# A change to a kernel

A Trainium2 kernel in raw Bass. Each change is traced through the code before it is run; then its result is given, and at the end why.

## The inputs

From the reference program:

~~~python
D_MODEL = 1024
BATCH = 1
SEQ = 128
DEPTH = 2
DEC_BATCH = 1
DEC_SEQ = 512
PAST_LEN = 128
GRID_W = 64
HEAD_DIM = 64
N_Q_HEADS = 8
N_KV_HEADS = 2
Q_PER_KV = N_Q_HEADS // N_KV_HEADS
ATTN_WIDTH = N_Q_HEADS * HEAD_DIM
KV_WIDTH = N_KV_HEADS * HEAD_DIM
WINDOW = 128
BLOCK = 128
ROPE_BASE = 10000.0
ROT_AXIS = HEAD_DIM // 2
SG_GROUPS = 8
SG_CHUNK = 128
SG_WIDTH = D_MODEL - ATTN_WIDTH
SG_GROUP_DIM = SG_WIDTH // SG_GROUPS
IN_WIDTH = ATTN_WIDTH + 2 * KV_WIDTH + 2 * SG_WIDTH
SPLITS = (ATTN_WIDTH, ATTN_WIDTH + KV_WIDTH, ATTN_WIDTH + 2 * KV_WIDTH,
          ATTN_WIDTH + 2 * KV_WIDTH + SG_WIDTH)
PEER_HEADS = 8
PEER_KEYS = 128
PEER_EXPERTS = PEER_KEYS * PEER_KEYS
PEER_QDIM = 256
PEER_HALF = PEER_QDIM // 2
PEER_TOPK = 16
TOKEN_BLOCK = 128
LN_EPS = 1e-5
NEG_INF = -1e30
DEEPNORM_ALPHA = (2.0 * DEPTH) ** 0.25
DEEPNORM_BETA = (8.0 * DEPTH) ** -0.25
kernel_name = 'hymba_gmlp_swa_peer_deepnorm_step'
_drawn_inputs = setup_inputs
def setup_inputs(seed: int = 0) -> dict:
    key = jax.random.key(seed)
    ks = jax.random.split(key, 32)
    f32 = jnp.float32
    nrm = lambda k, shape, s: (jax.random.normal(k, shape, f32) * s)
    D = D_MODEL
    return {
        'x_prompt': nrm(ks[0], (BATCH, SEQ, D), 1.0),
        'x_sample': nrm(ks[1], (DEC_BATCH, DEC_SEQ, D), 1.0),
        'cache_k': nrm(ks[2], (DEC_BATCH, DEPTH, PAST_LEN, N_KV_HEADS, HEAD_DIM), 1.0),
        'cache_v': nrm(ks[3], (DEC_BATCH, DEPTH, PAST_LEN, N_KV_HEADS, HEAD_DIM), 1.0),
        'c': nrm(ks[4], (DEC_BATCH, D), 1.0),
        'c_ctx': nrm(ks[5], (D,), 1.0),
        'w_mod': nrm(ks[6], (DEPTH, D, 6 * D), D ** -0.5),
        'b_mod': nrm(ks[7], (DEPTH, 6 * D), 0.02),
        'w_in': nrm(ks[8], (DEPTH, D, IN_WIDTH), D ** -0.5),
        'sg_ln_g': 1.0 + nrm(ks[9], (DEPTH, SG_WIDTH), 0.02),
        'sg_ln_b': nrm(ks[10], (DEPTH, SG_WIDTH), 0.02),
        'w_s': nrm(ks[11], (DEPTH, SG_GROUPS, SG_CHUNK, SG_CHUNK), SG_CHUNK ** -0.5),
        'b_s': nrm(ks[12], (DEPTH, SG_GROUPS, SG_CHUNK), 0.02),
        'attn_sink': nrm(ks[13], (DEPTH, N_Q_HEADS), 0.1),
        'w_o': nrm(ks[14], (DEPTH, D, D), D ** -0.5 * DEEPNORM_BETA),
        'ln1_g': 1.0 + nrm(ks[15], (DEPTH, D), 0.02),
        'ln1_b': nrm(ks[16], (DEPTH, D), 0.02),
        'peer_wq': nrm(ks[17], (DEPTH, D, PEER_HEADS * PEER_QDIM), D ** -0.5),
        'peer_k1': nrm(ks[18], (DEPTH, PEER_KEYS, PEER_HALF), PEER_HALF ** -0.5),
        'peer_k2': nrm(ks[19], (DEPTH, PEER_KEYS, PEER_HALF), PEER_HALF ** -0.5),
        'peer_u': nrm(ks[20], (DEPTH, PEER_EXPERTS, D), D ** -0.5),
        'peer_v': nrm(ks[21], (DEPTH, PEER_EXPERTS, D), DEEPNORM_BETA),
        'ln2_g': 1.0 + nrm(ks[22], (DEPTH, D), 0.02),
        'ln2_b': nrm(ks[23], (DEPTH, D), 0.02),
    }
def setup_inputs(seed=0):
    import zlib
    import numpy as np
    out = dict(_drawn_inputs(seed))
    spreads = {}
    factors = {'sg_ln_g': 4.285, 'sg_ln_b': 4.36, 'b_s': 4.445, 'attn_sink': 55.798}
    for name, (base, spread) in spreads.items():
        noise = np.random.default_rng([zlib.crc32(name.encode()), seed]).standard_normal(out[name].shape)
        drawn = base * np.exp(spread * noise) if base else spread * noise
        out[name] = __import__('jax').numpy.asarray(drawn.astype(out[name].dtype))
    for name, factor in factors.items():
        out[name] = (out[name] * factor).astype(out[name].dtype)
    return out
~~~

## The kernel

This version passes the check below. Parts that the changes do not touch are left out, as marked.

~~~python
from contextlib import ExitStack
import concourse.bass as bass
from concourse import mybir
F32 = mybir.dt.float32
U32 = mybir.dt.uint32
ALU = mybir.AluOpType
ACT = mybir.ActivationFunctionType
AX = mybir.AxisListType
P = 128
D = 1024
DC = D // P
DEPTH = 2
TILES = 5
# ... lines 14 to 18 left out
V_DENSE = [3, 4, 1]
# ... lines 20 to 25 left out
KEYS = 128
# ... lines 27 to 30 left out
ALPHA = (2.0 * DEPTH) ** 0.25
EPS = 1e-5
NEG = -8e30
# ... lines 34 to 39 stand in the diff
STEP = 2
QUAD = 4
SUB = 16
SUBS = len(V_DENSE) * P // SUB
ACT_SUBS = TOKENS // SUB
CHUNKS = P // QUAD
LAST = 4
# ... lines 47 to 65 left out
def u_order():
    order = []
    for b in range(KEYS):
# ... lines 69 to 73 left out
        if 100 <= b < 120:
            order.append(("g", 3, 12 + b - 100))
        if b == 121:
            order.append(("slT", 4))
    order += [("g", 4, q) for q in range(CHUNKS)]
    return order + [("slT", 1)] + [("g", 1, q) for q in range(CHUNKS)]
def dense_tail():
    order = [(b, t) for b in range(KEYS - LAST) for t in range(len(V_DENSE))]
    return order + [(b, t) for t in range(len(V_DENSE)) for b in range(KEYS - LAST, KEYS)]
ACC = ["P0", "P1", "P2", "P3", "T0", "T1"]
# ... lines 84 to 93 stand in the diff
            jobs += [(("in", g, n, t), banks[t]) for t in range(nt)]
# ... lines 95 to 100 stand in the diff
            jobs += [(("score", g, t, h), f"P{h % 4}") for h in range(AHEAD)]
            jobs.append((("gate", g, t), "V"))
            for h in range(HEADS):
                if h + AHEAD < HEADS:
                    jobs.append((("score", g, t, h + AHEAD), f"P{(h + AHEAD) % 4}"))
                jobs.append((("pT", g, t, h), f"T{h % 2}"))
                if h == 6:
                    jobs.append((("yT", g, t), "V"))
            if t + 1 < nt:
                jobs.append((("qT", g, t + 1), "V"))
            jobs.append((("attn", g, t), "O"))
        for t in range(nt):
# ... lines 113 to 135 stand in the diff
    return l * TILES + (tiles + 1)
def x_of(l, k):
    return x_at(l, FINISHED.index(k) + 1)
def row_at(l, phase, k, row):
    nth = l * len(GATHERED + [0, 2]) * SLOTS
    for ph, tile, lo, hi in ROWS:
        if (ph, tile) == (phase, k) and lo <= row < hi:
            break
# ... lines 144 to 150 stand in the diff
    acts_d = nc.dram_tensor("acts_d", (DEPTH, KEYS // 4, P, 4 * TOKENS), F32, kind="Internal").ap()
    gate_d = nc.dram_tensor("gate_d", (DEPTH, SUBS, P, KEYS * SUB), F32, kind="Internal").ap()
    tables = (peer_u.rearrange("l e d -> (l e) d"), peer_v.rearrange("l e d -> (l e) d"))
    v_blocks = peer_v.rearrange("l (b p) d -> l b p d", p=P)
    def chunks(w):
        return w.rearrange("l (c p) n -> l p c n", p=P)
    with ExitStack() as ctx:
        def sb(name, shape, dt=F32):
            return ctx.enter_context(nc.sbuf_tensor(name, shape, dt))
        def sem(name):
            return ctx.enter_context(nc.semaphore(name))
        x = sb("x", [P, TILES, D])
        h2 = sb("h2", [P, TILES, D])
        area = sb("area", [P, 6 * D])
        q_sb = area[:, 0:2048].rearrange("p (t n) -> p t n", t=4)
        su = area[:, 2048:4096].rearrange("p (t n) -> p t n", t=4)
# ... lines 167 to 173 stand in the diff
        sg_rows = late[:, 0:1024].rearrange("p (a n) -> p a n", a=2)
        wsT = late[:, 1024:2048].rearrange("p (s n) -> p s n", s=SGG)
# ... lines 176 to 181 stand in the diff
        dense_h2 = h2[:, 3:TILES, :].rearrange("p t n -> p (t n)")
        oh_a = dense_h2[:, 0:1024].rearrange("p (s t n) -> p s t n", s=2, t=QUAD)
        oh_b = dense_h2[:, 1024:2048].rearrange("p (s t n) -> p s t n", s=2, t=QUAD)
        act_in = dense_h2.rearrange("p (s b n) -> p s b n", s=2, b=4)
        gate_in = [hT[:, 0:6, :].rearrange("p c n -> p (c n)").rearrange("p (s e t) -> p s e t", s=SUBS, t=SUB),
                   area[:, 2048:5120].rearrange("p (s e t) -> p s e t", s=SUBS, t=SUB)]
        wexp_T = area[:, 5120:6144].rearrange("p (b n) -> p b n", b=4)
        wdot_T = hT[:, 6, :].rearrange("p (b n) -> p b n", b=4)
# ... lines 190 to 228 left out
            return dots[:, k, :].rearrange("p (h j) -> p h j", h=PH)
        tmp = sb("tmp", [P, 512])
# ... lines 231 to 237 stand in the diff
        rstd = sb("rstd", [P, 1])
        nr = sb("nr", [P, 3])
# ... lines 240 to 245 left out
        bank = {b: ctx.enter_context(nc.psum_tensor(b, [P, 512], F32))
                for b in ("P0", "P1", "P2", "P3", "T0", "T1", "O", "V")}
        full = {b: sem(f"full_{b}") for b in bank}
        emptied = {b: sem(f"emptied_{b}") for b in bank}
# ... lines 250 to 260 stand in the diff
        rows_in = sem("rows_in")
        row3_in = sem("row3_in")
# ... lines 263 to 288 left out
        y_out = sem("y_out")
        block = ctx.enter_context(nc.Block())
# ... lines 291 to 321 stand in the diff
                sp.dma_start(wsT[:], w_sT[l]).then_inc(layer_in, 16)
                sp.dma_start(bsT[:], b_sT[l]).then_inc(layer_in, 16)
                sp.dma_start(keys[:], keysT[l]).then_inc(layer_in, 16)
                sp.dma_start(sink[:], attn_sink[l].partition_broadcast(P)).then_inc(layer_in, 16)
                sp.dma_start(sg_rows[:, 0, :], sg_ln_g[l].partition_broadcast(P)).then_inc(layer_in, 16)
                sp.dma_start(sg_rows[:, 1, :], sg_ln_b[l].partition_broadcast(P)).then_inc(layer_in, 16)
                sp.dma_start(k_sb[:, 4, :], cache_k[0, l].rearrange("s a d -> s (a d)")).then_inc(layer_in, 16)
                sp.dma_start(v_sb[:, 4, 0:3:2, :], cache_v[0, l]).then_inc(layer_in, 16)
# ... lines 330 to 332 left out
                for gi, g in enumerate(GROUPS):
                    last = len(GROUPS[g]) - 1
                    plan = [("in", n, w_in, c0, w) for n, (c0, w) in enumerate(IN_COLS)]
                    plan += [("out", n, w_o, n * COLS, COLS) for n in range(2)]
                    plan += [("query", n, peer_wq, n * COLS, COLS) for n in range(4)]
# ... lines 338 to 343 stand in the diff
                        for q in range(4):
                            if len(ends) >= WR:
                                sp.wait_ge(*ends[len(ends) - WR])
                            elif l and len(ends) == WR - 1:
                                sp.wait_ge(full[BANK["acc", 2, 1]], full_at(("acc", 2, 1), l - 1))
                            elif l:
                                sp.wait_ge(v_done, l * V_DONE - WR + len(ends) + 2)
                            sp.dma_start(w_ring[:, slot % WR, :, 0:width],
                                         chunks(w)[l, :, 2 * q:2 * q + 2, c0:c0 + width]
# ... lines 353 to 360 left out
                    if g == "P":
                        sp.wait_ge(emptied[BANK["in", "P", 1, 0]], emptied_at(("in", "P", 1, 0), l))
# ... lines 363 to 365 left out
                sp.dma_start(row3[:, 0, :], mod_rows[l, 1, 3].partition_broadcast(P)).then_inc(row3_in, 16)
                sp.dma_start(row3[:, 1, :], ln2_g[l].partition_broadcast(P)).then_inc(row3_in, 16)
                sp.dma_start(row3[:, 2, :], ln2_b[l].partition_broadcast(P)).then_inc(row3_in, 16)
                for b in range(KEYS):
                    if b < WR:
                        sp.wait_ge(*ends[len(ends) - WR + b])
                    else:
                        sp.wait_ge(full[BANK["u", b - WR]], full_at(("u", b - WR), l))
# ... lines 374 to 384 left out
                for b in range(KEYS):
                    if b < WR:
                        sp.wait_ge(full[BANK["u", KEYS - WR + b]], full_at(("u", KEYS - WR + b), l))
# ... lines 388 to 391 left out
                    if b == 3:
                        sp.wait_ge(gelu_done, l * 3 + 1)
                        sp.dma_start(h2[:, 0, :], mod_rows[l, 0, 3].partition_broadcast(P)).then_inc(gateP_in, 16)
# ... lines 395 to 409 left out
            for k in FINISHED:
                sp.wait_ge(x_done, x_of(DEPTH - 1, k))
# ... lines 412 to 416 left out
            sp.wait_ge(state_out, 32 * DEPTH)
        @block.gpsimd
        def _(pool):
            pool.memset(ident[:], 0.0).then_inc(built, 1)
# ... lines 421 to 423 left out
            pool.affine_select(out=ident[:], in_=ident[:], compare_op=ALU.not_equal, fill=1.0, base=0,
                               pattern=[[-1, P]], channel_multiplier=1).then_inc(built, 1)
            pool.affine_select(out=mask[:, P:2 * P], in_=mask[:, P:2 * P], compare_op=ALU.is_ge, fill=NEG, base=0,
# ... lines 427 to 432 stand in the diff
                        pool.wait_ge(idx_ready, l * len(GATHERED) + k + 1)
                    for r in range(lo, hi):
                        b, uses = row_at(l, phase, k, r)
                        pool.wait_ge(row_used[b], uses + 1)
                        pool.indirect_dma_start(
                            out=ring[:, b, :], out_offset=None, in_=tables["uv".index(phase)],
                            in_offset=bass.IndirectOffsetOnAxis(ap=eidx[:, k, r:r + 1], axis=0),
                        ).then_inc(row_full[b], 16)
# ... lines 441 to 469 stand in the diff
                    pe.wait_ge(emptied[BANK[job]], emptied_at(job, l) - 1)
                    return bank[BANK[job]]
                def finish(mm, job):
# ... lines 473 to 478 stand in the diff
                    taken_slots[0] += 1
                    return s
                def project(kind, g, n, width):
                    nt = len(GROUPS[g])
                    for q in range(4):
                        w = w_ring[:, slot()]
                        for t in range(nt):
                            job = (kind, g, n, t)
                            out = begin(job) if q == 0 else bank[BANK[job]]
# ... lines 488 to 509 left out
                def tokens_T(g, t):
                    pe.wait_ge(h2_ready, l * TILES + (GROUPS[g][t] + 1))
                    for half in range(2):
                        job = ("hT", g, t, half)
                        out = begin(job)
                        for c in range(4):
                            at = (4 * half + c) * P
# ... lines 517 to 524 left out
                def attend(g, t):
# ... lines 526 to 556 left out
                    for h in range(HEADS):
# ... lines 558 to 567 left out
                        if h == 6:
                            taken(("gate", g, t))
                            job = ("yT", g, t)
                            out = begin(job)
                            for c in range(4):
                                mm = pe.transpose(out[:, c * P:(c + 1) * P], su[:, t, c * P:(c + 1) * P], ident[:])
                            finish(mm, job)
                    if t + 1 < len(GROUPS[g]):
                        queries(g, t + 1)
# ... lines 577 to 582 stand in the diff
                        job = ("xT", g, c)
                        out = begin(job)
                        for t, k in enumerate(tiles):
                            mm = pe.transpose(out[:, t * P:(t + 1) * P], x[:, k, c * P:(c + 1) * P], ident[:])
                        finish(mm, job)
                    taken(("xT", g, DC - 2))
                    taken(("xT", g, DC - 1))
                    for n, (_, width) in enumerate(IN_COLS):
                        project("in", g, n, width)
                    pe.wait_ge(layer_in, (l + 1) * (16 * 8))
                    if g == "S":
                        job = ("cT", g)
                        finish(pe.transpose(begin(job)[:, 0:P], k_sb[:, 4, :], ident[:]), job)
                        taken(job)
                    job = ("kT", g)
                    out = begin(job)
                    for t in range(nt):
                        taken(("in", g, 1, t))
# ... lines 601 to 606 stand in the diff
                    for t in range(nt):
                        taken(("yT", g, t))
                        taken(("attn", g, t))
# ... lines 610 to 615 stand in the diff
                    for n in range(4):
                        for q in range(4):
                            w = w_ring[:, slot()]
                            for j in range(4):
                                job = ("query", g, 4 * n + j)
                                out = begin(job) if q == 0 else bank[BANK[job]]
                                for c in (2 * q, 2 * q + 1):
                                    mm = pe.matmul(out[:, 0:nt * P], w[:, c % 2, j * P:(j + 1) * P], hT[:, c, 0:nt * P],
                                                   start=c == 0, stop=c == DC - 1)
                                if q == 3:
                                    finish(mm, job)
                            if q < 3:
                                mm.then_inc(w_used, 1)
                        for j in range(4):
                            job = ("keys", g, 4 * n + j)
                            out = begin(job)
                            taken(("query", g, 4 * n + j))
                            for t in range(nt):
# ... lines 634 to 639 stand in the diff
                    if job[0] == "u":
                        w = uv_ring[:, slot(), :]
                        for c in range(DC):
                            mm = pe.matmul(out[:, 0:TOKENS], w[:, c * P:(c + 1) * P], hT[:, c, TOKENS:2 * TOKENS],
                                           start=c == 0, stop=c == DC - 1)
                    elif job[0] == "slT":
                        pe.wait_ge(slots_ready, l * len(V_DENSE) + V_DENSE.index(k) + 1)
                        for i, src in enumerate((kept[0], kept[1], weights_of(1)) if k == 1 else (r1[:], r2[:], gsm[:, 3])):
                            mm = pe.transpose(out[:, i * P:(i + 1) * P], src.rearrange("p h j -> p (h j)"), ident[:])
# ... lines 649 to 659 left out
                for b, t in dense_tail():
# ... lines 661 to 666 left out
                    for half in range(2):
                        mm = pe.matmul(bank[ACC[2 * t + half]][:, :], w, uv_ring[:, held[b], half * 512:(half + 1) * 512],
                                       start=b == 0, stop=b == KEYS - 1)
                        if b == KEYS - 1:
                            finish(mm, ("acc", t, half))
                    if t == len(V_DENSE) - 1 and b < KEYS - 1:
# ... lines 673 to 691 stand in the diff
                                   ).then_inc(emptied[BANK[job]], 1)
                def attend(g, t):
# ... lines 694 to 698 left out
                    for h in range(HEADS + 2):
                        if h < HEADS:
# ... lines 701 to 704 left out
                            act.activation(exps[h % 4][:, 0:width], exps[h % 4][:, 0:width], ACT.Exp,
                                           bias=negmax[:, k % 2, h:h + 1], accum_out=rsum[:, k % 2, h:h + 1]
                                           ).then_inc(probs_done, 1)
                        if h > 1:
                            hh = h - 2
                            job = ("pT", g, t, hh)
                            act.activation(pT[:, hh // 4, 0:width // P, hh % 4 * P:(hh % 4 + 1) * P],
                                           ready(job)[:, 0:width].rearrange("p (i n) -> p i n", n=P), ACT.Copy
                                           ).then_inc(emptied[BANK[job]], 1)
                        if h == HEADS:
                            job = ("yT", g, t)
                            act.activation(hT[:, 4:8, t * P:(t + 1) * P],
                                           ready(job)[:, :].rearrange("p (c n) -> p c n", c=4), ACT.Copy
                                           ).then_inc(emptied[BANK[job]], 1)
# ... lines 719 to 721 left out
                    act.activation(hT[:, 0:4, t * P:(t + 1) * P],
                                   ready(job)[:, :].rearrange("p (c n) -> p c n", c=4), ACT.Copy
                                   ).then_inc(emptied[BANK[job]], 1)
# ... lines 725 to 728 left out
                def top_softmax(k):
                    act.wait_ge(top_ready, l * TILES + SEARCHED.index(k) + 1)
# ... lines 731 to 736 stand in the diff
                                       scale=mcol[:, l, 8 + c, gi:gi + 1],
                                       bias=mcol[:, l, c, gi:gi + 1]).then_inc(emptied[BANK[job]], 1)
                    for n, dst in ((2, su), (3, sv)):
                        for t in range(nt):
                            job = ("in", g, n, t)
                            act.activation(dst[:, t, :], ready(job)[:, :], ACT.Gelu_apprx_tanh
                                           ).then_inc(emptied[BANK[job]], 1)
                    if g == "S":
                        job = ("cT", g)
                        act.activation(kT[:, 4, :], ready(job)[:, 0:P], ACT.Copy).then_inc(emptied[BANK[job]], 1)
# ... lines 747 to 754 stand in the diff
                            act.activation(hT[:, 4 * half:4 * half + 4, t * P:(t + 1) * P],
                                           ready(job)[:, :].rearrange("p (c n) -> p c n", c=4), ACT.Copy
                                           ).then_inc(emptied[BANK[job]], 1)
                    if g == "S":
                        gelu_dots(0)
                    for j in range(2 * PH + 1):
                        if j < 2 * PH:
                            job = ("query", g, j)
                            act.activation(qh[:, j % 2, 0:nt * P], ready(job)[:, 0:nt * P], ACT.Copy
                                           ).then_inc(emptied[BANK[job]], 1)
                        if j:
                            job = ("keys", g, j - 1)
                            src = ready(job)
                            if g == "S":
                                act.activation(scores[:, :, j - 1, :], src[:, P:4 * P].rearrange("p (t n) -> p t n", n=P),
                                               ACT.Copy)
                            if j > 8:
# ... lines 772 to 777 stand in the diff
                    for b in range(2 * i, 2 * i + 2):
                        act.wait_ge(emptied[BANK["u", b]], emptied_at(("u", b), l))
                    act.dma_start(acts_d[l, i // 2, :, i % 2 * 2 * TOKENS:(i % 2 + 1) * 2 * TOKENS],
                                  act_st[:, i % 2].rearrange("p b n -> p (b n)")).then_inc(act_out[i % 2], 16)
                for job in u_order():
                    if job[0] == "u":
# ... lines 784 to 786 left out
                        act.activation(act_st[:, b // 2 % 2, b % 2, :], ready(job)[:, 0:TOKENS], ACT.Gelu_apprx_tanh
                                       ).then_inc(emptied[BANK[job]], 1)
# ... lines 789 to 798 left out
                    elif job[0] == "slT":
                        act.activation(slotT.rearrange("p a n -> p (a n)"), ready(job)[:, 0:3 * P], ACT.Copy
                                       ).then_inc(emptied[BANK[job]], 1)
                    else:
                        _, k, q = job
                        s, col = divmod(V_DENSE.index(k) * CHUNKS + q, SUB // QUAD)
                        if col == 0 and s >= 2:
                            act.wait_ge(gate_out[s % 2], l * 16 * (SUBS // 2) + 16 * (s // 2))
                        act.activation(gate_st[:, s % 2, :, col * QUAD:(col + 1) * QUAD],
                                       ready(job)[:, :].rearrange("p (t e) -> p e t", t=QUAD), ACT.Copy
                                       ).then_inc(emptied[BANK[job]], 1)
                        if col == SUB // QUAD - 1:
                            act.wait_ge(emptied[BANK["g", k, q - 1]], emptied_at(("g", k, q - 1), l))
                            act.wait_ge(emptied[BANK[job]], emptied_at(job, l))
# ... lines 813 to 816 left out
                for b in range(KEYS):
# ... lines 818 to 820 left out
                    act.activation(wdot_T[:, b % 4, :].rearrange("p (s t) -> p s t", t=SUB),
                                   gate_in[b // 8 % 2][:, ACT_SUBS:SUBS, b % 8, :], ACT.Copy).then_inc(wdot_ready, 1)
# ... lines 823 to 827 left out
        def _(dve):
            for b in bank:
                dve.sem_inc(emptied[b], 1)
# ... lines 831 to 847 stand in the diff
                    chain[0] += 1
                    ins.then_inc(vchain, 1)
                    dve.wait_ge(vchain, chain[0])
                def ready(job):
                    dve.wait_ge(full[BANK[job]], full_at(job, l))
                    return bank[BANK[job]]
# ... lines 854 to 859 stand in the diff
                        link(dve.bn_stats(stats[:, i, :], src[:, i * 512:(i + 1) * 512]))
                    link(dve.bn_aggr(mv[:], stats[:, 0:n, :]))
                    link(dve.tensor_scalar(nr[:, 0:1], mv[:, 1:2], EPS, None, ALU.add))
                    link(dve.tensor_scalar(nr[:, 1:2], nr[:, 0:1], -0.5, None, ALU.mult))
                    link(dve.tensor_single_scalar(guess[:], nr[:, 0:1].bitcast(U32), 1, ALU.logical_shift_right))
                    link(dve.tensor_scalar(rstd[:].bitcast(U32), guess[:], -1.0, float(0x5f3759df), ALU.mult, ALU.add))
                    for _ in range(3):
                        link(dve.scalar_tensor_tensor(nr[:, 2:3], rstd[:], nr[:, 1:2], rstd[:], ALU.mult, ALU.mult))
                        link(dve.scalar_tensor_tensor(rstd[:], nr[:, 2:3], 1.5, rstd[:], ALU.add, ALU.mult))
# ... lines 869 to 873 left out
                def finish_tile(k, total):
# ... lines 875 to 877 left out
                    dve.tensor_tensor(x[:, k, :], x[:, k, :], row3[:, 2, :], ALU.add).then_inc(x_done, 1)
# ... lines 879 to 887 left out
                def dot_rows(k, lo, hi):
                    for row in range(lo, hi):
                        b, uses = row_at(l, "u", k, row)
                        dve.wait_ge(row_full[b], (uses + 1) * 16)
                        dve.scalar_tensor_tensor(ring[:, b, :], ring[:, b, :], 1.0, h2[:, k, :], ALU.mult, ALU.mult,
                                                 accum_out=dots[:, k, row:row + 1]).then_inc(row_used[b], 1)
# ... lines 894 to 897 left out
                def add_rows(k, lo, hi):
                    for row in range(lo, hi):
                        b, uses = row_at(l, "v", k, row)
                        dve.wait_ge(row_full[b], (uses + 1) * 16)
                        if row:
                            before, old = row_at(l, "v", k, row - 1)
                            dve.wait_ge(row_used[before], old + 2)
                            dve.scalar_tensor_tensor(acc[k], ring[:, b, :], dots[:, k, row:row + 1], acc[k], ALU.mult,
                                                     ALU.add).then_inc(row_used[b], 1)
# ... lines 907 to 920 left out
                def first_tile_keys(g, j):
                    job = ("keys", g, j)
                    dve.wait_ge(emptied[BANK[job]], emptied_at(job, l))
# ... lines 924 to 963 left out
                def expert_numbers(k):
# ... lines 965 to 967 left out
                    dve.tensor_scalar(eidx[:, k, :].rearrange("p (h j) -> p h j", h=PH), number,
                                      float(l * EXPERTS), None, ALU.add).then_inc(idx_ready, 1)
# ... lines 970 to 998 left out
                def one_hots(k, q):
                    n = V_DENSE.index(k) * CHUNKS + q
                    if q == 0:
                        dve.wait_ge(emptied["O"], emptied_at(("slT", k), l))
                    if n >= 2:
                        pk, pq = divmod(n - 2, CHUNKS)
                        old = ("g", V_DENSE[pk], pq)
                        dve.wait_ge(full[BANK[old]], full_at(old, l))
# ... lines 1007 to 1067 left out
                def norm_sv(g, t):
                    job = ("in", g, 3, t)
                    dve.wait_ge(emptied[BANK[job]], emptied_at(job, l))
                    layer_norm_stats(sv[:, t, :], AW)
                    link(dve.tensor_tensor(sv[:, t, :], sv[:, t, :], sg_rows[:, 0, :], ALU.mult))
                    dve.tensor_tensor(sv[:, t, :], sv[:, t, :], sg_rows[:, 1, :], ALU.add).then_inc(sv_ready, 1)
# ... lines 1074 to 1106 left out
                def residual(g, n, t):
# ... lines 1108 to 1112 left out
                    link(dve.scalar_tensor_tensor(x[:, k, cols], x[:, k, cols], ALPHA, tmp[:], ALU.mult, ALU.add))
                def norm_modulate(g, t):
                    k = GROUPS[g][t]
                    layer_norm_stats(x[:, k, :], D)
                    link(dve.tensor_tensor(x[:, k, :], x[:, k, :], row5[:, LN1G, :], ALU.mult))
                    link(dve.tensor_tensor(x[:, k, :], x[:, k, :], row5[:, LN1B, :], ALU.add))
                    link(dve.tensor_tensor(h2[:, k, :], x[:, k, :], row5[:, SCALE2, :], ALU.mult))
                    dve.tensor_tensor(h2[:, k, :], h2[:, k, :], row5[:, SHIFT2, :], ALU.add).then_inc(h2_ready, 1)
                    dve.wait_ge(h2_ready, l * TILES + (k + 1))
# ... lines 1122 to 1132 stand in the diff
                    for t in range(nt):
                        norm_sv(g, t)
# ... lines 1135 to 1139 left out
                    for t in range(nt):
                        for n in range(2):
                            residual(g, n, t)
# ... lines 1143 to 1152 stand in the diff
                    dot_rows(1, 2 * i, 2 * i + 2)
                    choosing(3, i)
# ... lines 1155 to 1193 left out
def _constants():
# ... lines 1195 to 1204 left out
    both = both.reshape(2, 4, P, HD).transpose(2, 0, 1, 3).reshape(P, -1)
    return np.concatenate([both, np.tile(np.arange(KEYS, dtype=np.float32), (P, 1))], 1)
def kernel(**inputs):
# ... lines 1208 to 1210 left out
    a = {name: np.asarray(v) for name, v in inputs.items()}
    laid = {
# ... lines 1213 to 1219 stand in the diff
        "attn_sink": a["attn_sink"],
        "w_o": np.concatenate([a["w_o"][:, 0:AW].reshape(DEPTH, KV, HEADS // KV, HD, D).transpose(0, 2, 1, 3, 4)
                               .reshape(DEPTH, AW, D), a["w_o"][:, AW:]], 1), "ln1_g": a["ln1_g"], "ln1_b": a["ln1_b"],
# ... lines 1223 to 1225 left out
        "peer_uT": a["peer_u"].reshape(DEPTH, KEYS, P, DC, P).transpose(0, 1, 4, 3, 2).reshape(DEPTH, KEYS, P, D),
# ... lines 1227 to 1231 left out
    for name, v in laid.items():
        v = np.ascontiguousarray(v)
        arrays[f"in_{name}_dram"] = v
        args.append(nc.dram_tensor(f"in_{name}_dram", v.shape, mybir.dt.from_np(v.dtype), kind="ExternalInput").ap())
    for i, (shape, dtype) in enumerate(_OUTS):
        args.append(nc.dram_tensor(f"out_{i}_dram", shape, mybir.dt.from_np(np.dtype(dtype)),
                                   kind="ExternalOutput").ap())
# ... lines 1239 to 1241 left out
~~~

## The check

Each version is built for the chip and then run in the instruction-level simulator with its race detector on. The run must end, and the outputs must be finite and agree with the reference within bounds. A version can fail by a data race, a semaphore race, a deadlock, NaN or inf, wrong values, a read of memory that it has not written, or a refusal by the build. The simulator fills memory that was never written with NaN and refuses most reads of bytes that still belong to an earlier tile. The race detector takes semaphore waits and drains, with what follows from them, as order. Queue order serves between TensorE's matmuls and transposes, except in the row-tile case below; on another engine it does not order a compute instruction's write after an earlier compute instruction's read, whatever the distance. It also counts as data races, when nothing orders them, two engines on one PSUM bank and 32-partition quadrant, reads included; two matmuls from different row tiles of one tiling mode into one bank and quadrant; and two Pool instructions in which different Q7 cores both read or both write the same 16 partitions, the cores being counted from each operand's start partition. A wait on an engine's compute instruction covers its earlier compute instructions. Most reads of SBUF or PSUM bytes last written under another tensor's name are refused, padding included.

## Change 1, to the kernel above

~~~diff
--- before.py
+++ after.py
@@ -34,6 +34,7 @@
 LOWEST = -3.4e38
 WR = 8
 MR = 6
+MODS = DEPTH * 12
 GP = 8
 COLS = 512
 IN_COLS = [(0, 512), (512, 256), (768, 512), (1280, 512)]
@@ -84,10 +85,26 @@
 ROWS = [("u", 0, 0, SLOTS), ("v", 0, 0, PV_EARLY), ("u", 1, 0, SLOTS), ("v", 0, PV_EARLY, SLOTS), ("u", 2, 0, SLOTS),
         ("v", 2, 0, SLOTS)]
 FINISHED = [0, 2, 3, 4, 1]
-def plan_jobs():
+MOD_BANKS = ["O", "V"]
+def mod_at(point):
+    return {"begin": range(0, 4), "projected": range(4, 12), "summed": range(12, 14), ("query", 0): [14],
+            ("query", 1): [15], ("query", 2): [16], ("query", 3): [17], "end": range(18, MODS)}[point]
+def mod_of(i):
+    return divmod(i, 12)
+def mod_jobs(point):
+    order = []
+    for i in mod_at(point):
+        order.append(("mod", i))
+        if i and mod_of(i - 1)[1] < 4:
+            order.append(("modT", i - 1))
+    return order
+def plan_jobs(l):
     jobs = []
+    def modulation(point):
+        return [(job, MOD_BANKS[job[1] % 2]) for job in mod_jobs(point)] if l == 0 and g == "P" else []
     for g, tiles in GROUPS.items():
         nt = len(tiles)
+        jobs += modulation("begin")
         jobs += [(("xT", g, c), f"T{c % 2}") for c in range(DC)]
         for n in range(4):
             banks = ["P0", "P1", "P2", "P3"] if n % 2 else ["T0", "T1", "O", "V"]
@@ -95,6 +112,7 @@
         if g == "S":
             jobs.append((("cT", g), "T1"))
         jobs.append((("kT", g), "T0"))
+        jobs += modulation("projected")
         for t in range(nt):
             if t == 0:
                 jobs.append((("qT", g, t), "V"))
@@ -113,23 +131,26 @@
             jobs += [(("out", g, n, t), f"P{(2 * t + n) % 4}") for n in range(2)]
             if t:
                 jobs += [(("hT", g, t - 1, half), f"T{half}") for half in range(2)]
+        jobs += modulation("summed")
         jobs += [(("hT", g, nt - 1, half), f"T{half}") for half in range(2)]
         for n in range(4):
             for j in range(4):
                 jobs.append((("query", g, 4 * n + j), f"P{j}"))
             for j in range(4):
                 jobs.append((("keys", g, 4 * n + j), f"T{j % 2}"))
+            jobs += modulation(("query", n))
+        jobs += modulation("end")
     for job in u_order():
         jobs.append((job, {"u": f"P{job[1] % 4}", "slT": "O", "g": f"T{job[-1] % 2}"}[job[0]]))
     jobs += [(("acc", t, half), ACC[2 * t + half]) for t in range(len(V_DENSE)) for half in range(2)]
     return jobs
 BANK, NTH, TOTAL = {}, {}, {}
-for _job, _bank in plan_jobs():
-    TOTAL[_bank] = TOTAL.get(_bank, 0) + 1
-    BANK[_job], NTH[_job] = _bank, TOTAL[_bank]
-MOD_USES = DEPTH * 6
+for _l in range(DEPTH):
+    for _job, _bank in plan_jobs(_l):
+        TOTAL[_bank] = TOTAL.get(_bank, 0) + 1
+        BANK[_job], NTH[_l, _job] = _bank, TOTAL[_bank]
 def full_at(job, l):
-    return (MOD_USES if BANK[job][0] == "P" else 0) + l * TOTAL[BANK[job]] + NTH[job]
+    return NTH[l, job]
 def emptied_at(job, l):
     return full_at(job, l) + 1
 def x_at(l, tiles):
@@ -144,7 +165,7 @@
         nth += hi - lo
     nth += row - lo
     return nth % GP, nth // GP
-def build(nc, x_prompt, x_sample, cache_k, cache_v, cond, w_mod, b_col, b_mod, w_in, sg_ln_g, sg_ln_b,
+def build(nc, x_prompt, x_sample, cache_k, cache_v, cond, w_mod, b_mod, w_in, sg_ln_g, sg_ln_b,
           w_sT, b_sT, attn_sink, w_o, ln1_g, ln1_b, peer_wq, keysT, peer_u, peer_v, peer_uT, ln2_g, ln2_b, consts,
           y_prompt, y_sample, state_k, state_v):
     mod_rows = nc.dram_tensor("mod_rows", (DEPTH, 2, 4, D), F32, kind="Internal").ap()
@@ -167,7 +188,6 @@
         sv = area[:, 4096:6144].rearrange("p (t n) -> p t n", t=4)
         GATE1, LN1G, LN1B, SCALE2, SHIFT2 = range(5)
         row5 = area[:, 0:5120].rearrange("p (r n) -> p r n", r=5)
-        m_slots = area[:, :].rearrange("p (s c n) -> p s c n", s=MR, c=2)
         scores = area[:, :].rearrange("p (t j n) -> p t j n", t=3, j=2 * PH)
         row3 = sb("row3", [P, 3, D])
         late = sb("late", [P, 2 * D])
@@ -176,6 +196,9 @@
         act_st = late[:, 0:1024].rearrange("p (s b n) -> p s b n", s=2, b=2)
         ring = sb("ring", [P, GP, D])
         gate_st = area[:, 2048:6144].rearrange("p (s e t) -> p s e t", s=2, e=KEYS)
+        m_slots = ring[:, 0:MR, :].rearrange("p s (c n) -> p s c n", c=2)
+        m_bias = ring[0:2, MR, :].rearrange("a (s n) -> a s n", s=2)
+        m_sum = ring[0:2, MR + 1, :].rearrange("a (s n) -> a s n", s=2)
         w_ring = sb("w_ring", [P, WR, 2, COLS])
         uv_ring = w_ring[:].rearrange("p s c n -> p s (c n)")
         hT = sb("hT", [P, DC, 512])
@@ -231,7 +254,6 @@
         qh = probs
         ident = sb("ident", [P, P])
         cT = sb("cT", [P, DC, 2])
-        bcol = sb("bcol", [P, DEPTH, 16])
         mcol = sb("mcol", [P, DEPTH, 16, 2])
         stats = sb("stats", [P, 2, 6])
         mv = sb("mv", [P, 2])
@@ -250,11 +272,10 @@
         const_in = sem("const_in")
         built = sem("built")
         silu_done = sem("silu_done")
-        bcol_done = sem("bcol_done")
         m_full = [sem(f"m_full{i}") for i in range(MR)]
         m_used = sem("m_used")
-        brow_in = sem("brow_in")
-        mod_stored = sem("mod_stored")
+        m_bias_in = [sem(f"m_bias_in{i}") for i in range(2)]
+        mod_stored = [[sem(f"mod_stored{i}_{j}") for j in range(2)] for i in range(DEPTH)]
         w_full = [sem(f"w_full{i}") for i in range(WR)]
         w_used = sem("w_used")
         layer_in = sem("layer_in")
@@ -291,31 +312,9 @@
         @block.sync
         def _(sp):
             sp.dma_start(cT[:], cond).then_inc(const_in, 16)
-            sp.dma_start(bcol[:], b_col).then_inc(const_in, 16)
             sp.dma_start(cst[:], consts).then_inc(const_in, 16)
             sp.dma_start(x[:, 0, :], x_prompt[0]).then_inc(const_in, 16)
             sp.dma_start(x[:, 1:5, :], x_sample[0].rearrange("(t p) d -> p t d", p=P)).then_inc(const_in, 16)
-            for l in range(DEPTH):
-                sp.wait_ge(emptied["P3"], l * 6 + 1)
-                sp.dma_start(h2[0:2, 0:4, :], b_mod[l, 2 * D:6 * D].rearrange("(a r n) -> a r n", a=1, n=D)
-                             .rearrange("a r n -> (a r) n").partition_broadcast(2)).then_inc(brow_in, 16)
-                for n in range(12):
-                    for q in range(4):
-                        u = 4 * n + q
-                        if u >= MR:
-                            pn, pq = divmod(u - MR, 4)
-                            if pq < 3:
-                                sp.wait_ge(m_used, l * 36 + 3 * pn + pq + 1)
-                            else:
-                                sp.wait_ge(full["P3" if pn < 4 else f"P{pn % 4}"],
-                                           l * 6 + (pn + 1 if pn < 4 else 4 + pn // 4))
-                        sp.dma_start(m_slots[:, u % MR], chunks(w_mod)[l, :, 2 * q:2 * q + 2, n * COLS:(n + 1) * COLS]
-                                     ).then_inc(m_full[u % MR], 16)
-                for b in range(4):
-                    sp.wait_ge(emptied[f"P{b}"], (l + 1) * 6 + 1)
-                sp.dma_start(mod_rows[l].rearrange("a r n -> a (r n)"),
-                             hT[0:2, :, :].rearrange("a c n -> a (c n)")).then_inc(mod_stored, 16)
-                sp.wait_ge(mod_stored, (l + 1) * 16)
             for l in range(DEPTH):
                 if l:
                     sp.wait_ge(x_done, x_of(l - 1, 0))
@@ -338,6 +337,9 @@
                     for kind, n, w, c0, width in plan:
                         if kind == "query" and n == 0:
                             sp.wait_ge(full[BANK["yT", g, last]], full_at(("yT", g, last), l))
+                            if g == "P":
+                                for j in range(2):
+                                    sp.wait_ge(mod_stored[l][j], 16 * 4)
                             for r, src in ((GATE1, mod_rows[l, gi, 0]), (LN1G, ln1_g[l]), (LN1B, ln1_b[l]),
                                            (SCALE2, mod_rows[l, gi, 2]), (SHIFT2, mod_rows[l, gi, 1])):
                                 sp.dma_start(row5[:, r, :], src.partition_broadcast(P)).then_inc(rows_in, 16)
@@ -427,6 +429,26 @@
                                pattern=[[1, P]], channel_multiplier=-1).then_inc(built, 1)
             pool.affine_select(out=mask[:, 3 * P:4 * P], in_=mask[:, 3 * P:4 * P], compare_op=ALU.is_ge, fill=NEG,
                                base=0, pattern=[[-1, P]], channel_multiplier=1).then_inc(built, 1)
+            for i in range(MODS):
+                ml, n = mod_of(i)
+                if i >= 2:
+                    pool.wait_ge(emptied[MOD_BANKS[i % 2]], emptied_at(("mod", i - 2), 0))
+                pool.dma_start(m_bias[:, i % 2, :], b_mod[ml, n * COLS:(n + 1) * COLS].partition_broadcast(2)
+                               ).then_inc(m_bias_in[i % 2], 16)
+                for q in range(4):
+                    u = 4 * i + q
+                    if u >= MR:
+                        pi, pq = divmod(u - MR, 4)
+                        if pq < 3:
+                            pool.wait_ge(m_used, 3 * pi + pq + 1)
+                        else:
+                            pool.wait_ge(full[BANK["mod", pi]], full_at(("mod", pi), 0))
+                    pool.dma_start(m_slots[:, u % MR], chunks(w_mod)[ml, :, 2 * q:2 * q + 2, n * COLS:(n + 1) * COLS]
+                                   ).then_inc(m_full[u % MR], 16)
+            pool.wait_ge(full[BANK["mod", MODS - 1]], full_at(("mod", MODS - 1), 0))
+            for ml in range(DEPTH):
+                for j in range(2):
+                    pool.wait_ge(mod_stored[ml][j], 16 * 4)
             for l in range(DEPTH):
                 for phase, k, lo, hi in ROWS:
                     if phase == "u":
@@ -441,29 +463,8 @@
         @block.tensor
         def _(pe):
             pe.wait_ge(silu_done, 1)
-            for l in range(DEPTH):
-                for n in range(12):
-                    for q in range(4):
-                        u = 4 * n + q
-                        pe.wait_ge(m_full[u % MR], l * (16 * 48 // MR) + 16 * (u // MR + 1))
-                        for j in range(4 if n < 4 else 1):
-                            b = f"P{j if n < 4 else n % 4}"
-                            if q == 0:
-                                pe.wait_ge(emptied[b], l * 6 + (n + 1 if n < 4 else 4 + n // 4))
-                            for c in (2 * q, 2 * q + 1):
-                                if n < 4:
-                                    mm = pe.matmul(bank[b][:, 0:2], m_slots[:, u % MR, c % 2, j * P:(j + 1) * P],
-                                                   cT[:, c, :], start=c == 0, stop=c == DC - 1)
-                                else:
-                                    mm = pe.matmul(bank[b][0:2, :], cT[:, c, :], m_slots[:, u % MR, c % 2, :],
-                                                   start=c == 0, stop=c == DC - 1)
-                            if q == 3:
-                                mm.then_inc(full[b], 1)
-                        if q < 3:
-                            mm.then_inc(m_used, 1)
             pe.wait_ge(built, 6)
-            pe.wait_ge(mod_stored, 16 * DEPTH)
-            pe.wait_ge(const_in, 16 * 5)
+            pe.wait_ge(const_in, 16 * 4)
             taken_slots = [0]
             for l in range(DEPTH):
                 def begin(job):
@@ -473,6 +474,24 @@
                     mm.then_inc(full[BANK[job]], 1)
                 def taken(job):
                     pe.wait_ge(emptied[BANK[job]], emptied_at(job, l))
+                def modulation(point):
+                    for job in mod_jobs(point) if l == 0 and g == "P" else []:
+                        kind, i = job
+                        out = begin(job)
+                        if kind == "mod":
+                            for q in range(4):
+                                u = 4 * i + q
+                                pe.wait_ge(m_full[u % MR], 16 * (u // MR + 1))
+                                for c in (2 * q, 2 * q + 1):
+                                    mm = pe.matmul(out[0:2, :], cT[:, c, :], m_slots[:, u % MR, c % 2, :],
+                                                   start=c == 0, stop=c == DC - 1)
+                                if q < 3:
+                                    mm.then_inc(m_used, 1)
+                            finish(mm, job)
+                        else:
+                            for j in range(4):
+                                mm = pe.transpose(out[:, 2 * j:2 * j + 2], m_sum[:, i % 2, j * P:(j + 1) * P], ident[0:2, 0:2])
+                            finish(mm, job)
                 def slot():
                     s, nth = taken_slots[0] % WR, taken_slots[0] // WR
                     pe.wait_ge(w_full[s], 16 * (nth + 1))
@@ -577,6 +596,7 @@
                     weigh(1)
                 for g, tiles in GROUPS.items():
                     nt = len(tiles)
+                    modulation("begin")
                     if l:
                         pe.wait_ge(x_done, x_of(l - 1, 0) if g == "P" else x_at(l, 0))
                     for c in range(DC):
@@ -601,6 +621,7 @@
                         mm = pe.transpose(out[:, t * P:(t + 1) * P], k_sb[:, t, :], ident[:])
                     finish(mm, job)
                     taken(job)
+                    modulation("projected")
                     for t in range(nt):
                         attend(g, t)
                     ws = []
@@ -610,6 +631,7 @@
                         project_out(g, t, ws)
                         if t:
                             tokens_T(g, t - 1)
+                    modulation("summed")
                     tokens_T(g, nt - 1)
                     taken(("hT", g, nt - 1, 0))
                     taken(("hT", g, nt - 1, 1))
@@ -634,6 +656,8 @@
                                 mm = pe.matmul(out[:, t * P:(t + 1) * P], qh[:, j % 2, t * P:(t + 1) * P],
                                                keys[:, j % 2, :], start=True, stop=True)
                             finish(mm, job)
+                        modulation(("query", n))
+                    modulation("end")
                 for job in u_order():
                     out = begin(job)
                     k = job[1]
@@ -673,19 +697,23 @@
                         mm.then_inc(v_done, 1)
         @block.scalar
         def _(act):
-            act.wait_ge(const_in, 16 * 5)
+            act.wait_ge(const_in, 16 * 4)
             act.activation(cT[:], cT[:], ACT.Silu).then_inc(silu_done, 1)
-            act.wait_ge(bcol_done, 1)
-            for l in range(DEPTH):
-                for n in range(4):
-                    for j in range(4):
-                        act.wait_ge(full[f"P{j}"], l * 6 + (n + 1))
-                        act.activation(mcol[:, l, 4 * n + j, :], bank[f"P{j}"][:, 0:2], ACT.Identity,
-                                       bias=bcol[:, l, 4 * n + j:4 * n + j + 1]).then_inc(emptied[f"P{j}"], 1)
             for l in range(DEPTH):
                 def ready(job):
                     act.wait_ge(full[BANK[job]], full_at(job, l))
                     return bank[BANK[job]]
+                def modulation(point):
+                    for kind, i in mod_jobs(point) if l == 0 and g == "P" else []:
+                        ml, n = mod_of(i)
+                        if kind == "modT":
+                            act.activation(mcol[:, ml, 4 * n:4 * n + 4, :].rearrange("p j a -> p (j a)"),
+                                           ready((kind, i))[:, 0:8], ACT.Copy).then_inc(emptied[BANK[kind, i]], 1)
+                        elif n >= 4:
+                            act.wait_ge(emptied[BANK[kind, i]], emptied_at((kind, i), 0))
+                            row, col = divmod((n - 4) * COLS, D)
+                            act.dma_start(mod_rows[ml, :, row, col:col + COLS], m_sum[:, i % 2, :]
+                                          ).then_inc(mod_stored[ml][i % 2], 16)
                 def queries(g, t):
                     job = ("qT", g, t)
                     act.activation(qT[:].rearrange("p a n -> p (a n)"), ready(job)[:, :], ACT.Copy
@@ -731,6 +759,9 @@
                     act.activation(gsm[:, min(k, 3)], gsm[:, min(k, 3)], ACT.Exp).then_inc(top_exp, 1)
                 for gi, (g, tiles) in enumerate(GROUPS.items()):
                     nt = len(tiles)
+                    modulation("begin")
+                    if g == "P":
+                        act.wait_ge(emptied[BANK["modT", 12 * l + 3]], emptied_at(("modT", 12 * l + 3), 0))
                     for c in range(DC):
                         job = ("xT", g, c)
                         act.activation(hT[:, c, 0:nt * P], ready(job)[:, 0:nt * P], ACT.Identity,
@@ -747,8 +778,10 @@
                     job = ("kT", g)
                     act.activation(kT[:, 0:nt, :].rearrange("p t n -> p (t n)"), ready(job)[:, 0:nt * P], ACT.Copy
                                    ).then_inc(emptied[BANK[job]], 1)
+                    modulation("projected")
                     for t in range(nt):
                         attend(g, t)
+                    modulation("summed")
                     for t in range(nt):
                         for half in range(2):
                             job = ("hT", g, t, half)
@@ -772,6 +805,9 @@
                                 act.wait_ge(key_used, l * (4 * PH) + (gi * 2 * PH + j - 8))
                             act.activation(key_ring[:, (j - 1) % 8, :], src[:, 0:P], ACT.Copy
                                            ).then_inc(emptied[BANK[job]], 1)
+                            if j % 4 == 0:
+                                modulation(("query", j // 4 - 1))
+                    modulation("end")
                     if g == "P":
                         top_softmax(0)
                 def store_acts(i):
@@ -831,17 +867,7 @@
             for s in row_used:
                 dve.sem_inc(s, 1)
             dve.sem_inc(x_done, 1)
-            dve.wait_ge(const_in, 16 * 5)
-            dve.tensor_scalar(bcol[:, :, 8:16], bcol[:, :, 8:16], 1.0, None, ALU.add).then_inc(bcol_done, 1)
-            for l in range(DEPTH):
-                dve.wait_ge(brow_in, (l + 1) * 16)
-                for n in range(4, 12):
-                    b = f"P{n % 4}"
-                    dve.wait_ge(full[b], l * 6 + (4 + n // 4))
-                    row, col = divmod((n - 4) * COLS, D)
-                    dve.scalar_tensor_tensor(hT[0:2, n - 4, :], bank[b][0:2, :], 1.0 if row == 2 else 0.0,
-                                             h2[0:2, row, col:col + COLS], ALU.add, ALU.add
-                                             ).then_inc(emptied[b], 1)
+            dve.wait_ge(const_in, 16 * 4)
             for l in range(DEPTH):
                 chain = [0]
                 def link(ins):
@@ -854,6 +880,19 @@
                 def empty(ins, job):
                     ins.then_inc(emptied[BANK[job]], 1)
                     dve.wait_ge(emptied[BANK[job]], emptied_at(job, l))
+                def modulation(point):
+                    for kind, i in mod_jobs(point) if l == 0 and g == "P" else []:
+                        if kind == "mod":
+                            ml, n = mod_of(i)
+                            dve.wait_ge(m_bias_in[i % 2], 16 * (i // 2 + 1))
+                            if i >= 2 and mod_of(i - 2)[1] < 4:
+                                dve.wait_ge(full[BANK["modT", i - 2]], full_at(("modT", i - 2), 0))
+                            elif i >= 2:
+                                pl, pn = mod_of(i - 2)
+                                dve.wait_ge(mod_stored[pl][i % 2], 16 * ((pn - 4) // 2 + 1))
+                            empty(dve.scalar_tensor_tensor(m_sum[:, i % 2, :], ready((kind, i))[0:2, :],
+                                                           1.0 if n // 2 in (1, 4) else 0.0, m_bias[:, i % 2, :],
+                                                           ALU.add, ALU.add), (kind, i))
                 def layer_norm_stats(src, width):
                     n = width // 512
                     for i in range(n):
@@ -1122,11 +1161,13 @@
                 for gi, (g, tiles) in enumerate(GROUPS.items()):
                     nt = len(tiles)
                     latent = g == "S"
+                    modulation("begin")
                     for n in range(2):
                         for t in range(nt):
                             take_qk(g, n, t)
                             if latent:
                                 prompt_rows(2)
+                    modulation("projected")
                     dve.wait_ge(layer_in, (l + 1) * (16 * 8))
                     if latent:
                         prompt_rows(8)
@@ -1143,10 +1184,14 @@
                         norm_modulate(g, t)
                     if latent:
                         expert_weights(0)
+                    modulation("summed")
                     for j in range(2 * PH):
                         if latent:
                             add_rows(0, 4 * j, 4 * j + 4)
                         first_tile_keys(g, j)
+                        if j % 4 == 3:
+                            modulation(("query", j // 4))
+                    modulation("end")
                     for step in range(6):
                         choose(tiles[0], step)
                 for i in range(2 * PH + 6):
@@ -1213,7 +1258,6 @@
         "x_prompt": a["x_prompt"], "x_sample": a["x_sample"], "cache_k": a["cache_k"], "cache_v": a["cache_v"],
         "cond": np.stack([a["c_ctx"], a["c"][0]]).reshape(2, DC, P).transpose(2, 1, 0),
         "w_mod": a["w_mod"],
-        "b_col": a["b_mod"][:, 0:2 * D].reshape(DEPTH, 16, P).transpose(2, 0, 1),
         "b_mod": a["b_mod"],
         "w_in": a["w_in"], "sg_ln_g": a["sg_ln_g"], "sg_ln_b": a["sg_ln_b"],
         "w_sT": a["w_s"].transpose(0, 3, 1, 2), "b_sT": a["b_s"].transpose(0, 2, 1),
~~~

### Trace

1. The hunks, in order.
   - Constants: `MODS` = 24.
   - Planning: `MOD_BANKS`, `mod_at`, `mod_of`, `mod_jobs`. `plan_jobs(l)` puts "mod" and "modT" jobs on banks O and V. `NTH` is keyed by layer and `full_at` returns it.
   - `build`: drops `b_col`. `m_slots` moves from `area` to `ring` rows 0-5; `m_bias` and `m_sum` take rows 6 and 7, partitions 0-1. `bcol` goes.
   - Semaphores: `bcol_done` and `brow_in` go; `m_bias_in[2]` and `mod_stored[2][2]` come.
   - SP: the modulation prologue goes; a wait on `mod_stored[l][j]` precedes the row5 loads.
   - Pool: loads bias and `w_mod` slots for 24 jobs, then waits before its gathers.
   - TensorE, ScalarE, VectorE: prologues removed, `modulation(point)` called at several points. ScalarE gains a wait on "modT" `12 * l + 3`. `const_in` drops to 64.
   - Host: `b_col` removed.

2. Constants. The `const_in` DMAs left on SP are cT, cst and two for x: 4 × 16 = 64, which matches `16 * 4` on three engines. The +1 rows were `bcol` 8:16 (n = 2, 3) and row 2 (n = 8, 9). `n // 2 in (1, 4)` selects exactly 2, 3, 8, 9.

3. Slot ring. Job i uses u = 4i..4i+3 modulo 6.
   - First trip: u = 0..5 go without a wait.
   - u = 6 (i = 1, q = 2) recycles u = 0: pi = 0, pq = 0, so `m_used` >= 1.
   - u = 9 recycles u = 3: pq = 3, so it waits for full of mod 0.
   - Last, u = 95 recycles u = 89: pi = 22, pq = 1, so `m_used` >= 68, the second increment of job 22.
   - `m_full` wants 16 × (95 // 6 + 1) = 256, and slot 5 receives 16 loads.

   Each load on a semaphore follows consumption of the one before, so no two are in flight together. The counts hold.

4. Bias and sum slots.
   - Pool refills `m_bias` i only after mod i-2 is emptied by VectorE, the reader.
   - VectorE overwrites `m_sum` after modT i-2 is full, or after `mod_stored` reaches 16 × ((pn - 4) // 2 + 1): pn = 4 gives 16, pn = 10 gives 64. Each layer stores n = 4..11, four per parity, so 64 is the full total.
   - For i = 12 the predecessor is (0, 10), which needs `mod_stored[0][0]` >= 64.

   Only one store per semaphore is outstanding, so partial DMA counts cannot mix.

5. Handing `ring` to the gathers. Could a gather land on live modulation bytes? Pool waits for full of mod 23, the last modulation instruction on TensorE, which covers the earlier slot reads and transposes. It then waits for all four `mod_stored` totals. The store of mod 23 comes after VectorE's read of the last bias. The gathers start clear of them.

6. Operands. The mod matmul has `cT[:, c, :]` stationary (128 × 2) and a 128 × 512 moving slot, giving a `[2, 512]` output: one 2 KiB bank. modT transposes `[2, 128]` into `out[:, 2j:2j+2]`, filling 8 fp32 columns, which ScalarE copies as `[P, 8]` into `mcol`. VectorE's add takes one PSUM and one SBUF tensor input. The `ident` read comes after `built` >= 6. Nothing here breaks a rule.

7. `mod_jobs` by hand. It appends `("mod", i)`, then `("modT", i - 1)` when `mod_of(i - 1)[1] < 4`. For `"begin": range(0, 4)`:
   - i = 0: mod 0 (O).
   - i = 1: mod 1 (V), modT 0 (O).
   - i = 2: mod 2 (O), modT 1 (V).
   - i = 3: mod 3 (V), modT 2 (O).

   The list ends there. modT 3 is appended only at i = 4, and 4 is the first member of `"projected": range(4, 12)`. So "begin" transposes n = 0, 1, 2 and leaves n = 3 to "projected".

8. Does anything need modT 3 sooner? ScalarE at the top of group P runs `modulation("begin")`, then `act.wait_ge(emptied[BANK["modT", 12 * l + 3]], emptied_at(("modT", 12 * l + 3), 0))`. At l = 0 that is modT 3, on V. The only increment for modT 3 is ScalarE's own copy, `.then_inc(emptied[BANK[kind, i]], 1)`, inside `modulation("projected")`. That stands after this wait in the same in-order stream, past the xT loop, the gelu loop and the kT copy.

9. Could other increments meet the value? Take P as the first group with tile 0 alone; the definition of `GROUPS` is left out, though `x[:, 0, :]` from `x_prompt` and the "S" group's four tiles agree. The V jobs before modT 3 are then mod 1, modT 1, mod 3, because the "in" jobs with nt = 1 use only the first bank of each list. modT 3 is the 4th, so full is 4 and emptied is 5. `emptied` starts at 1 from `dve.sem_inc` and reaches 4 after the three. Another group order only raises both counts together: `emptied_at` always counts modT 3 itself.

10. Can V be emptied by a later job? TensorE takes jobs in plan order. After "begin" it does xT transposes; xT c = 2 reuses T0 and needs ScalarE's emptying of xT 0, which ScalarE performs only after the blocked wait. TensorE stops in `begin(("xT", "P", 2))`, so modT 3 is never issued. VectorE finishes mods 0-3 and then waits in `take_qk` for a projection that never starts. Pool's next stalls are on mod jobs that TensorE will not reach. No engine left running can increment `emptied["V"]`.

11. For l = 1 the wait names modT 15, produced at ("query", 2) by i = 16 in layer 0, well ahead. Only the first layer's wait is circular.

12. Forecast: the slot recycling, `mod_stored` counts and `ring` hand-over close. ScalarE's wait for modT 3, ahead of its own sole increment for it, is certain on every schedule and comes in the first group of layer 0, before any output exists. The expected result is a deadlock.

Verdict before the run: it deadlocks (chance of passing: 3 in 100).

### Result

The version deadlocked.

~~~text
DeadlockException: Deadlock detected!
simulate(): machine quiescent with 18 timeline(s) still parked — deadlock:
  Core 0: DVE waits for PE, PE waits for ACT, ACT waits for DVE.
  Core 0: DVE is stuck at I-19721 (TensorCopy, kernel.py:1097): full_T0 (Sem104) is 1 and must be >= 5. PE I-7142 (Matmult, kernel.py:606) would add 1, but PE is stuck at it; 206 more instructions would add to it.
  Core 0: PE is stuck at I-7142 (Matmult, kernel.py:606): emptied_T0 (Sem112) is 1 and must be >= 2. ACT I-16308 (Activation, kernel.py:767) would add 1, but comes 1 instruction after I-16307, where ACT is stuck; 207 more instructions would add to it.
  Core 0: ACT is stuck at I-16307 (EventSemaphore, just before kernel.py:767): emptied_V (Sem115) is 4 and
~~~

## Trying a fix

Step 8 found this: ACT's `emptied_V`, 4 in the cut message, needs the 5 of step 9, whose increment is ACT's later copy of modT 3. "begin" must also issue mod 4, whose entry appends modT 3; moving the wait would expose unwritten `mcol`.

~~~diff
--- before.py
+++ after.py
@@ -88,5 +88,5 @@
 MOD_BANKS = ["O", "V"]
 def mod_at(point):
-    return {"begin": range(0, 4), "projected": range(4, 12), "summed": range(12, 14), ("query", 0): [14],
+    return {"begin": range(0, 5), "projected": range(5, 12), "summed": range(12, 14), ("query", 0): [14],
             ("query", 1): [15], ("query", 2): [16], ("query", 3): [17], "end": range(18, MODS)}[point]
 def mod_of(i):
~~~

"begin" now ends with mod 4 and modT 3, so ScalarE's copy of modT 3 precedes its wait. Planner and all three engines share `mod_at`, so bank counts move together. Mod 4 reuses `m_sum` slot 0 after modT 2, and its store still counts first on `mod_stored[0][0]`. Layer 1's modT 15 already comes early. The remaining risk is a fault later in the run, in the query interleaving or in left-out lines, which the deadlock hid; the recount of the query waits closes. Chance of passing: 87 in 100.

The patched version passed the check.

The pass confirms that the deadlock is gone and, in the simulator, that the later modulation hand-offs close; the patched version was not run on a chip. The patch cures the fault. It gives up mod 4's place beside the "projected" jobs: TensorE now issues mod 4 ahead of the xT transposes. Emitting modT 3 at the end of "begin" in `mod_jobs` could keep mod 4 there, so the "must" written before the run was too strong.

## Why change 1 failed

A wait that stands in an in-order stream ahead of the sole increment able to meet it is met on no schedule. The rule comes from the code, and the message agrees: ACT is stuck just before its first xT copy, with `emptied_V` at 4. The message's cycle line says that ACT waits for DVE, and the detail of that is cut off. By the code, DVE's next increment of `emptied_V` is for mod 5, which TensorE may begin only after modT 3 is emptied, so it cannot meet the wait first. Before the change, ScalarE's prologue wrote all of `mcol` before the layer loop, and TensorE's wait for `mod_stored`, ahead of the first xT transpose, ordered those writes before their reads. The Trainium skill's hang guide names unsatisfiable semaphore waits as a kernel hang, so a chip would hang too (not run).

The trace in hindsight. The forecast of a deadlock was right. Steps 7, 8 and 10 decided it, and they hold: step 10's stopping places match the message for TensorE at the xT transposes and VectorE on `full_T0`.

Step 9 rested on the left-out `GROUPS`. The printed 4 and the `full_T0` target bear out that "P" is the first group, but both would be the same for any number of tiles in it. That it has one tile stays inferred from the code: the message is cut off before the target on V, which would be 5 for one to three tiles alike.

The failing run does not exercise steps 3 to 5 beyond the first jobs. The patched version keeps those lines, and its pass supports them in the simulator.

To carry over. Check that no engine waits for an increment that only code behind that wait can make. Where a schedule generator emits a follow-up one item late, list first what each point really emits.
